# A change to a kernel

A Trainium2 kernel in raw Bass. Each change is traced through the code before it is run; then its result is given, and at the end why.

## The inputs

From the reference program:

~~~python
D_MODEL = 1024
BATCH = 1
SEQ = 512
DEPTH = 1
MEM_LEN = 256
ATT_W = D_MODEL // 2
ATT_HD = 64
ATT_HEADS = ATT_W // ATT_HD
DILATED = ((128, 1), (512, 4), (2048, 16))
BLK = 128
ML_W = D_MODEL // 2
ML_HEADS = 4
ML_HD = ML_W // ML_HEADS
CHUNK = 128
CONV_K = 4
MIX_W = ATT_W + ML_W
SPLITS = [ATT_W, 2 * ATT_W, 3 * ATT_W, 3 * ATT_W + 2 * ML_W, 3 * ATT_W + 3 * ML_W, 3 * ATT_W + 4 * ML_W]
W_IN = 3 * ATT_W + 4 * ML_W + 2 * ML_HEADS
XA_HEADS = 4
XA_HD = D_MODEL // XA_HEADS
D_FF = ((8 * D_MODEL // 3 + 255) // 256) * 256
REL_BUCKETS = 32
REL_MAX_DIST = 2048
ALPHA = (2 * DEPTH) ** 0.25
BETA = (8 * DEPTH) ** -0.25
LN_EPS = 1e-5
NEG = -1e30
kernel_name = 'hymba_dilated_mlstm_macaron_deepnorm'
_drawn_inputs = setup_inputs
def setup_inputs(seed: int = 0) -> dict:
    key = jax.random.key(seed)
    ks = jax.random.split(key, 20)
    f32 = jnp.float32
    nrm = lambda k, shape, scale: jax.random.normal(k, shape, f32) * scale
    return {
        'x': nrm(ks[0], (BATCH, SEQ, D_MODEL), 1.0),
        'mem': nrm(ks[1], (BATCH, MEM_LEN, D_MODEL), 1.0),
        'rel_bias': nrm(ks[2], (REL_BUCKETS, ATT_HEADS), 0.1),
        'ln_g': 1.0 + nrm(ks[3], (DEPTH, 4, D_MODEL), 0.02),
        'ln_b': nrm(ks[4], (DEPTH, 4, D_MODEL), 0.02),
        'ffn_w_gate': nrm(ks[5], (DEPTH, 2, D_MODEL, D_FF), D_MODEL ** -0.5),
        'ffn_w_up': nrm(ks[6], (DEPTH, 2, D_MODEL, D_FF), D_MODEL ** -0.5),
        'ffn_w_down': nrm(ks[7], (DEPTH, 2, D_FF, D_MODEL), BETA * D_FF ** -0.5),
        'w_in': nrm(ks[8], (DEPTH, D_MODEL, W_IN), D_MODEL ** -0.5),
        'conv_w': nrm(ks[9], (DEPTH, CONV_K, 2 * ML_W), CONV_K ** -0.5),
        'conv_b': nrm(ks[10], (DEPTH, 2 * ML_W), 0.02),
        'ig_bias': nrm(ks[11], (DEPTH, ML_HEADS), 0.1),
        'fg_bias': jnp.linspace(3.0, 6.0, ML_HEADS, dtype=f32)[None] + nrm(ks[12], (DEPTH, ML_HEADS), 0.1),
        'ml_norm_g': 1.0 + nrm(ks[13], (DEPTH, ML_W), 0.02),
        'w_out': nrm(ks[14], (DEPTH, MIX_W, D_MODEL), BETA * MIX_W ** -0.5),
        'xq_w': nrm(ks[15], (DEPTH, D_MODEL, D_MODEL), D_MODEL ** -0.5),
        'xkv_w': nrm(ks[16], (DEPTH, D_MODEL, 2 * D_MODEL), D_MODEL ** -0.5),
        'xo_w': nrm(ks[17], (DEPTH, D_MODEL, D_MODEL), BETA * D_MODEL ** -0.5),
    }
def setup_inputs(seed=0):
    import zlib
    import numpy as np
    out = dict(_drawn_inputs(seed))
    spreads = {}
    factors = {'rel_bias': 8.0, 'conv_b': 8.0, 'ig_bias': 8.0, 'ml_norm_g': 8.0}
    for name, (base, spread) in spreads.items():
        noise = np.random.default_rng([zlib.crc32(name.encode()), seed]).standard_normal(out[name].shape)
        drawn = base * np.exp(spread * noise) if base else spread * noise
        out[name] = __import__('jax').numpy.asarray(drawn.astype(out[name].dtype))
    for name, factor in factors.items():
        out[name] = (out[name] * factor).astype(out[name].dtype)
    return out
~~~

## The kernel

This version passes the check below. Parts that the changes do not touch are left out, as marked.

~~~python
import math
from contextlib import ExitStack
import concourse.bass as bass
from concourse import mybir
F32 = mybir.dt.float32
F32R = mybir.dt.float32r
ALU = mybir.AluOpType
ACT = mybir.ActivationFunctionType
AXX = mybir.AxisListType.X
P = 128
LN_EPS = 1e-5
ALPHA = 2 ** 0.25
# ... lines 13 to 23 left out
        self.eng, self.sem, self.base, self.k = eng, sem, 0, 0
# ... lines 25 to 36 left out
def macaron_layer(nc, x, mem_cols, ln_g, ln_b, units, gate_cols, ig_bias, fg_bias, ml_g,
                  bias_by_key, lnm, conv_cols, g_rows, out):
    S, D = x.shape[1], x.shape[2]
    KT = D // P
    NB = S // P
    MB = mem_cols.shape[2] // P
    FT = FFN_TILES
    AH = bias_by_key.shape[0]
    AW = D // 2
    HD = AW // AH
    PAIRS = AH // 2
# ... lines 48 to 53 left out
    NA = AH * NB
    NX = XH * NB
    assert (S, D, MB, MW // MH, KT, HD, CK) == (512, 1024, 2, P, 8, 64, 4)
    assert FT % 3 == 1 and (FT - TAIL) % SPL == 0 and SPL == 2 * RAW
    U_F1 = KT - 4
    U_VA = U_F1 + 3 * FT
    U_QK = U_VA + 4
    U_C0 = U_QK + 2 * PAIRS
# ... lines 62 to 68 left out
    U_XQ = U_XV + KT
    U_XO = U_XQ + KT
    U_F2 = U_XO + KT
    U_END = U_F2 + 3 * FT
    U_FFN = [U_F1, U_F2]
    assert units.shape[0] == U_END and U_END % SPL == 0
    SPLIT_STEPS = [9, 10, 12, 13]
    DOWN = [(U_F1 + 2 * FT, FT, 0), (U_WO, KT, FT), (U_XO, KT, FT + KT), (U_F2 + 2 * FT, FT, FT + 2 * KT)]
    U_CONV = [U_C0, U_C0 + 1, U_C1, U_C1 + 1, U_C2, U_C2 + 1, U_C2 + 2, U_C2 + 3]
    G_QK = NB
    G_C0 = G_QK + 2 * PAIRS
    G_VM = G_C0 + 2
    G_C1 = G_VM + NB
# ... lines 82 to 87 stand in the diff
        start = -(-nc.sbuf_base // 64) * 64
        size = (nc.sbuf_usable_end - start) // 64 * 64 - 64
        ctx.enter_context(nc.sbuf_tensor("slab", [P, (size + start - nc.sbuf_base) // 4], F32))
        cursor = [start]
        def at(name, shape, offset, dt=F32):
            return nc.alloc_sbuf_tensor_at(name, shape, dt, offset=offset)
        def sb(name, shape, dt=F32):
            n = 4
            for s in shape[1:]:
                n *= s
            t = at(name, shape, cursor[0], dt)
            cursor[0] += -(-n // 32) * 32
            assert cursor[0] <= start + size, "SBUF is full"
# ... lines 101 to 110 left out
        nmax = sb("nmax", [P, NA])
        rsum = sb("rsum", [P, NA])
        rinv = sb("rinv", [P, NA])
# ... lines 114 to 130 left out
        hs_at = cursor[0]
        hhi = [at(f"hhi{s}", [P, S], hs_at + s * 4 * KB, F32R) for s in range(SPL)]
        hlo = [at(f"hlo{s}", [P, S], hs_at + s * 4 * KB + 2 * KB, F32R) for s in range(SPL)]
        wg_raw = at("wg_raw", [P, KT, GW], hs_at + 12 * KB)
        va = at("va", [P, NB, AW], hs_at)
        memn = at("memn", [P, KT, MB * P], hs_at)
        gsp = at("gsp", [P, MH, S], hs_at + 8 * KB)
        gdiag = at("gdiag", [P, MH * NB, P], hs_at + 16 * KB)
        wb = [at(f"wb{s}", [P, S], hs_at + (8 + 2 * s) * KB) for s in range(2)]
        lg = [at(f"lg{s}", [P, S], hs_at + (18 + 2 * s) * KB) for s in range(3)]
        cursor[0] += 24 * KB
        ar = cursor[0]
        XTF = [0, ar + 121 * KB // 2]
        xth = [at("xth0", [P, KT, S], ar, F32R), at("xth1", [P, KT, S], ar + 32 * KB, F32R),
               at("xth2", [P, KT, S], ar, F32R), at("xth3", [P, KT, S], XTF[1], F32R)]
        xtl = [at("xtl0", [P, KT, S], ar + 16 * KB, F32R), at("xtl1", [P, KT, S], ar + 48 * KB, F32R),
               at("xtl2", [P, KT, S], ar + 16 * KB, F32R), at("xtl3", [P, KT, S], XTF[1] + 16 * KB, F32R)]
        hb = [at("h0", [P, FT * S], ar + 32 * KB), at("h1", [P, FT * S], ar)]
        eg = [[at(f"eg0_{s}", [P, S], ar + (76 + 2 * s) * KB) for s in range(3)],
              [at(f"eg1_{s}", [P, S], ar + (44 + 2 * s) * KB) for s in range(3)]]
# ... lines 151 to 156 stand in the diff
        ew = [at(f"ew{s}", [P, S], ar + (78 + 2 * s) * KB) for s in range(2)]
        vx = at("vx", [P, NB, MH, P + 1], ar + 82 * KB)
        grow = at("grow", [MH, S], ar + 82 * KB + NB * MH * (P + 1) * 4)
        wg_hi = at("wg_hi", [P, KT, GW], ar + 82 * KB + NB * MH * (P + 1) * 4, F32R)
        wg_lo = at("wg_lo", [P, KT, GW], ar + 82 * KB + NB * MH * (P + 1) * 4 + KT * GW * 4, F32R)
        mth = at("mth", [P, KT, MB * P], ar + 32 * KB, F32R)
        mtl = at("mtl", [P, KT, MB * P], ar + 40 * KB, F32R)
        km = at("km", [P, KT, MB * P], ar + 48 * KB)
        xpt = [at(f"xpt{s}", [P, MB, S], ar + (56 + 4 * s) * KB) for s in range(2)]
        xp = [at(f"xp{s}", [P, MB * P], ar + (64 + s) * KB) for s in range(3)]
        vmem = at("vmem", [P, MB, D], ar + 72 * KB)
        qx = [at(f"qx{s}", [P, S], ar + (80 + 2 * s) * KB) for s in range(4)]
        squares = [at(f"squares{n}", [P, D], ar + (64 if n < 2 else 32) * KB) for n in range(4)]
        centered = [at(f"centered{n}", [P, D], ar + (68 if n < 2 else 36) * KB) for n in range(4)]
        cursor[0] += 185 * KB // 2
        assert cursor[0] <= start + size, (cursor[0], start + size)
        ps = [ctx.enter_context(nc.psum_tensor(f"ps{b}", [P, 512], F32)) for b in range(8)]
        def sem(name):
            return ctx.enter_context(nc.semaphore(name))
# ... lines 176 to 183 left out
        pool_ok = sem("pool_ok")
# ... lines 185 to 187 left out
        unit_used = sem("unit_used")
        hhi_done = sem("hhi_done")
        hlo_done = sem("hlo_done")
        wg_hi_done = sem("wg_hi_done")
        wg_done = sem("wg_done")
        eg_ready = sem("eg_ready")
        h_done = sem("h_done")
        grp_done = sem("grp_done")
        acc_done = sem("acc_done")
        mean_done = sem("mean_done")
        rstd_done = sem("rstd_done")
        ln_done = sem("ln_done")
        out_ready = sem("out_ready")
        xtr_done = sem("xtr_done")
# ... lines 202 to 207 stand in the diff
        fabs_done = sem("fabs_done")
        flog_done = sem("flog_done")
        rows_done = sem("rows_done")
        g_out = sem("g_out")
        gsp_in = sem("gsp_in")
        gcol_ready = sem("gcol_ready")
        acol_done = sem("acol_done")
        emin_done = sem("emin_done")
        lg_ready = sem("lg_ready")
        lg_done = sem("lg_done")
        nmax_done = sem("nmax_done")
        p_done = sem("p_done")
# ... lines 220 to 254 left out
        def _(sp):
# ... lines 256 to 265 left out
            for b in range(NB):
                for h in range(2):
                    c = slice(h * 512, h * 512 + 512)
# ... lines 269 to 272 left out
        def _(pool):
            nc.gpsimd.memset(ident[:, :], 0.0).then_inc(pool_step, 1)
            pool.wait_ge(pool_step, 1)
            nc.gpsimd.affine_select(out=ident[:, :], in_=ident[:, :], compare_op=ALU.not_equal, fill=1.0,
                                    base=0, pattern=[[-1, P]], channel_multiplier=1).then_inc(pool_ok, 1)
            nc.gpsimd.memset(vx[:, :, :, :], 1.0).then_inc(pool_ok, 1)
            pool.wait_ge(lo_done, KT - 2)
            pool.dma_start(wg_raw[:, :, :], gate_cols).then_inc(small_in, 16)
            pool.dma_start(ccol[:, :], conv_cols).then_inc(small_in, 16)
            pool.dma_start(lnm_sb[:, :], lnm).then_inc(small_in, 16)
            pool.dma_start(gbias[:, 0:1], ig_bias.rearrange("a h -> h a")).then_inc(small_in, 16)
            pool.dma_start(gbias[:, 1:2], fg_bias.rearrange("a h -> h a")).then_inc(small_in, 16)
            pool.dma_start(mlg[:, :], ml_g[0].partition_broadcast(P)).then_inc(small_in, 16)
            def load_gb(n):
                pool.dma_start(gb[:, 0, :], ln_g[0, n].partition_broadcast(P)).then_inc(gb_in, 16)
                pool.dma_start(gb[:, 1, :], ln_b[0, n].partition_broadcast(P)).then_inc(gb_in, 16)
            load_gb(0)
            for b in range(NB):
# ... lines 291 to 296 stand in the diff
                pool.dma_start(wb[h % 2][:, :], bias_by_key[h]).then_inc(wb_in[h % 2], 16)
            def bias_masked(h):
                pool.wait_ge(wb_in[h % 2], 16 * (h // 2 + 1))
                nc.gpsimd.tensor_tensor(wb[h % 2][:, :], wb[h % 2][:, :], lnm_sb[:, :], ALU.add).then_inc(wb_ready, 1)
            bias_in(0)
            bias_in(1)
            bias_masked(0)
            bias_masked(1)
            pool.wait_ge(rows_done, 1)
            pool.dma_start(g_rows, grow[:, :]).then_inc(g_out, 16)
            for h in range(2, AH):
                bias_in(h)
                bias_masked(h)
            pool.wait_ge(g_out, 16)
            pool.wait_ge(lg_done, NA)
            pool.dma_start(gsp[:, :, :], g_rows.partition_broadcast(P)).then_inc(gsp_in, 16)
            pool.wait_ge(gsp_in, 16)
            pool.wait_ge(tr_done, NA)
# ... lines 315 to 317 left out
            pool.wait_ge(pv_done, NA)
# ... lines 319 to 325 left out
        def _(pe):
            mm = nc.tensor.matmul
            def need(u, i=None):
                pe.wait_ge(lo_done, lin(u + 1, SPL, i))
            def three(dst, lh, ll, rh, rl, start, stop):
                mm(dst, lh, rh, start=start, stop=False)
                mm(dst, lh, rl, start=False, stop=False)
                return mm(dst, ll, rh, start=False, stop=stop)
            def cols_part(u, dst, xh, xl, k0, k1, rows=slice(None), used=True):
                s = u % SPL
                for k in range(k0, k1):
                    last = three(dst, whi[s][:, k * P:(k + 1) * P], wlo[s][:, k * P:(k + 1) * P],
                                 xh[:, k, rows], xl[:, k, rows], k == 0, k == KT - 1)
                if k1 == KT and used:
                    last.then_inc(unit_used, 1)
# ... lines 341 to 346 left out
            def ffn_up(n):
# ... lines 348 to 356 left out
                if n == 0:
                    for k in range(KT):
                        need(k)
                        for u in range(4):
                            cols = slice(u * P, (u + 1) * P)
                            last = three(ps[u][:, :], whi[k % SPL][:, cols], wlo[k % SPL][:, cols],
                                         xh[:, k, :], xl[:, k, :], k == 0, k == KT - 1)
                        last.then_inc(unit_used, 1)
                else:
                    for half in range(2):
                        pe.wait_ge(xlo_done, NB * 2 + 2 * half + 2)
                        rows = slice(half * 256, half * 256 + 256)
                        for u in range(4):
                            if half == 0:
                                need(u0 + u)
                            cols_part(u0 + u, ps[u][:, rows], xh, xl, 0, KT, rows, half == 1)
                            if half == 0 and u in (1, 2):
# ... lines 374 to 379 left out
            def product(n, k, b, start, stop, halves=(0, 1)):
                u0, nk, h0 = DOWN[n]
                u, s = u0 + k, (h0 + k) % SPL
                for half in halves:
                    c = slice(half * 512, half * 512 + 512)
                    last = three(ps[2 * b + half][:, :], hhi[s][:, b * P:(b + 1) * P],
# ... lines 386 to 391 left out
            def open_block(n, b, k0=0, k1=TAIL, used=False):
                for k in range(k0, k1):
# ... lines 394 to 396 left out
                    if used:
                        last.then_inc(unit_used, 1)
            def down(n, order, first):
                nk = DOWN[n][1]
                def k_tile(k, i=None):
# ... lines 402 to 407 left out
                    last.then_inc(unit_used, 1)
# ... lines 409 to 418 left out
                for b in range(NB):
                    for half in range(2):
                        end = b == NB - 1 and half == 1
                        for k in range(nk - TAIL, nk):
                            if b == 0 and half == 0:
                                need_both(n, k)
                            last = product(n, k, b, False, k == nk - 1, (half,))
                            if end:
                                last.then_inc(unit_used, 1)
# ... lines 428 to 431 left out
            def rows_block(u0, b, dst, xh, xl):
                for t in range(4):
# ... lines 434 to 441 left out
                    if b == NB - 1:
                        last.then_inc(unit_used, 1)
                if b < NB - 1:
                    last.then_inc(grp_done, 1)
            def warm(count):
                for _ in range(count):
                    mm(ps[7][:, 0:P], ident[:, :], ident[:, :], start=True, stop=True)
            pe.wait_ge(pool_ok, 1)
            warm(14)
            ffn_up(0)
            down(0, (3, 1, 2, 0), lambda b: pe.wait_ge(h_done, {3: 1, 1: FT - 2, 2: FT - 1, 0: FT}[b]))
            xh, xl = xth[1], xtl[1]
            for b in range(NB):
                if b in (1, 2):
                    transpose_rows(1, b + 1)
                pe.wait_ge(xlo_done, b + 1)
                rows_block(U_VA, b, ps[2 * b][:, :], xh, xl)
            pe.wait_ge(wg_done, 1)
# ... lines 460 to 469 stand in the diff
            def gate_columns():
                pe.wait_ge(rows_done, 1)
                for c in range(NB):
                    nc.tensor.transpose(ps[5][:, c * MH:(c + 1) * MH], r_a[:, c * P:(c + 1) * P], ident[0:MH, 0:MH])
                    last = nc.tensor.transpose(ps[5][:, 16 + c * MH:16 + (c + 1) * MH], r_f[:, c * P:(c + 1) * P],
                                               ident[0:MH, 0:MH])
# ... lines 476 to 491 stand in the diff
                    pe.wait_ge(pt_done, n - 1)
                if n >= 11 and n % 8 == 3:
                    pe.wait_ge(mt_ev, (n - 11) // 8 + 1)
                for j in range(n % NB + 1):
                    last = nc.tensor.transpose(ps[2 + n % 2][:, j * P:(j + 1) * P],
                                               lg[n % 3][:, j * P:(j + 1) * P], ident[:, :])
                last.then_inc(tr_done, 1)
            def values(n):
                h, i = divmod(n, NB)
                pe.wait_ge(pt_done, n + 1)
                if n == 1:
                    pe.wait_ge(acol_done, 1)
# ... lines 504 to 506 left out
                for j in range(i + 1):
                    last = mm(ps[4 + n % 2][:, 0:HD], pt[n % PTS][:, j * P:(j + 1) * P],
                              va[:, j, h * HD:(h + 1) * HD], start=j == 0, stop=j == i)
                last.then_inc(pv_done, 1)
            def transpose_o(t):
                if t < PAIRS:
                    pe.wait_ge(o_done, 2 * NB * (t + 1))
                    pe.wait_ge(pt_done, min(8 * t + 10, NA))
                else:
                    pe.wait_ge(hn_done, t - PAIRS + 1)
                if t:
                    pe.wait_ge(mt_ev, t)
                o = ob[t % 2 if t < PAIRS else t - PAIRS]
# ... lines 520 to 522 left out
            def attention(n):
                if 2 <= n < NA + 2:
                    transpose_p(n - 2)
                if n < NA and n % 8:
                    logits(n)
                if 3 <= n < NA + 3:
                    values(n - 3)
                if n < NA and n % 8 == 0:
                    logits(n)
            for n in range(NA):
                q = 2 + n // 4
                quarter = (U_QK + q, G_QK + q, 2 * (n % 4), 2 * (n % 4) + 2)
                if n % 8 == 0:
                    project(*quarter)
                attention(n)
                if n % 8 == 4 and n >= 12:
                    transpose_o((n - 12) // 8)
                if n == 2:
                    gate_columns()
# ... lines 542 to 548 stand in the diff
                rows_group(U_VM, G_VM, b)
            transpose_o(PAIRS - 1)
            rows_group(U_VM, G_VM, 3)
            def kq(h, j):
                s = NB * h + j
                if j == 0:
                    pe.wait_ge(conv_out, 2 * h + 2)
                if s < 2:
                    pe.wait_ge(lg_done, NA)
                else:
                    pe.wait_ge(st_done, s - 1)
                mm(ps[j % 2][:, 0:S - j * P], qk[(2 * h + 1) % 4][:, j * P:(j + 1) * P],
                   qk[(2 * h) % 4][:, j * P:S], start=True, stop=True).then_inc(kq_done, 1)
# ... lines 562 to 568 stand in the diff
                    pe.wait_ge(fin1_done, h)
                for i in range(NB):
                    c = 256 * (i % 2)
                    for j in range(i + 1):
                        slot = (NA + NB * h + j) % PTS
                        last = mm(ps[4 + i // 2][:, c:c + P + 1], pt[slot][:, (i - j) * P:(i - j + 1) * P],
                                  vx[:, j, h, :], start=j == 0, stop=j == i)
                last.then_inc(mpv_done, 1)
# ... lines 577 to 583 stand in the diff
                cols_part(U_XK + t, ps[6 + t % 2][:, 0:MB * P], mth, mtl, 0, KT)
            for h in range(MH):
                kq(h, 0)
                kq(h, 1)
                if h == 0:
                    project(U_C1, G_C1)
                elif h == 1:
                    project(U_C2, G_C2)
                elif h == 3:
                    mem_key(2)
                kq(h, 2)
                kq(h, 3)
                if h == 0:
                    project(U_C1 + 1, G_C1 + 1)
                    rows_group(U_OM, G_OM, 0)
                elif h == 1:
                    project(U_C2 + 1, G_C2 + 1)
                elif h == 3:
                    mem_key(3)
                numerators(h)
                if h == 0:
                    for b in range(1, NB):
                        rows_group(U_OM, G_OM, b)
                elif h == 1:
                    project(U_C2 + 2, G_C2 + 2)
                    project(U_C2 + 3, G_C2 + 3)
                elif h == 2:
# ... lines 611 to 613 left out
            for h in range(MH - 1):
                mem_key(5 + h)
                transpose_o(PAIRS + h)
            def first(b):
                if b == 3:
                    pe.wait_ge(xk_ev, KT)
                elif b == 0:
                    pe.wait_ge(st_done, NB * MH)
                elif b == 2:
# ... lines 623 to 628 left out
            for k in range(KT):
# ... lines 630 to 633 left out
                for b in range(MB):
                    for half in range(2):
                        c = slice(half * 512, half * 512 + 512)
                        last = three(ps[2 * b + half][:, :], mth[:, k, b * P:(b + 1) * P],
                                     mtl[:, k, b * P:(b + 1) * P], whi[u % SPL][:, c], wlo[u % SPL][:, c],
                                     k == 0, k == KT - 1)
                last.then_inc(unit_used, 1)
# ... lines 641 to 649 left out
            for n in range(NX + 4):
# ... lines 651 to 661 left out
                elif n == NX - NB:
# ... lines 663 to 665 left out
                if n < NX:
                    h, i = divmod(n, NB)
# ... lines 668 to 673 left out
                    for c in range(2):
                        last = mm(ps[n % 2][:, 0:MB * P], qx[(2 * h + c) % 4][:, i * P:(i + 1) * P],
                                  km[:, 2 * h + c, :], start=c == 0, stop=c == 1)
                    last.then_inc(xl_ready, 1)
                if n >= 6 and (n - 6) % NB < 2:
                    h, c = divmod(n - 6, NB)
# ... lines 680 to 683 left out
                    for b in range(MB):
                        last = mm(ps[4 + c][:, :], vmem[:, b, (2 * h + c) * P:(2 * h + c + 1) * P],
# ... lines 686 to 690 left out
                elif n < NX:
# ... lines 692 to 695 left out
                elif n == NX:
                    pe.wait_ge(xe_done, NX)
                    open_block(2, 0, 0, 2)
                elif n == NX + 1:
# ... lines 700 to 704 left out
        def _(act):
            step = Steps(act, a_step)
            def fn(*a, **k):
                return nc.scalar.activation(*a, **k)
            def split(c, i=None):
# ... lines 710 to 712 left out
                if i is not None or c >= SPL:
                    act.wait_ge(unit_used, lin(c - SPL + 1, SPL, i))
                fn(whi[c % SPL][:, :], raw[c % RAW][:, :], ACT.Copy).then_inc(hi_done, 1)
            def split_act(n, k, src, i=None):
                u0, nk, h0 = DOWN[n]
                if i is not None or k >= SPL:
                    act.wait_ge(unit_used, lin(u0 + k - SPL + 1, SPL, i))
                fn(hhi[(h0 + k) % SPL][:, :], src, ACT.Copy).then_inc(hhi_done, 1)
            def x_hi(n, b):
                act.wait_ge(xtr_done, NB * (n - 1) + b + 1)
                for h in range(2):
                    fn(xth[n][:, 4 * h:4 * h + 4, b * P:(b + 1) * P],
                       ps[2 * b + h][:, :].rearrange("p (k c) -> p k c", k=4), ACT.Copy).then_inc(xhi_done, 1)
            def inv_std(n, b):
                act.wait_ge(mean_done, NB * n + b + 1)
                step.link(fn(squares[n][:, :], xn[:, b, :], ACT.Square, bias=nmean[:, b:b + 1],
                             accum_out=sqsum[:, b:b + 1]))
                step.link(fn(rstd[:, b:b + 1], sqsum[:, b:b + 1], ACT.Ln, scale=1.0 / D, bias=eps_col[:, 0:1]))
                fn(rstd[:, b:b + 1], rstd[:, b:b + 1], ACT.Exp, scale=-0.5).then_inc(rstd_done, 1)
# ... lines 732 to 741 left out
            def ffn_up(n):
                u0 = U_FFN[n]
                act.preload_act_table_set("exp_and_others")
                def tile(f, i=None):
                    split(u0 + 2 * f + AHEAD, i)
                    act.wait_ge(unit_used, lin(u0 + 2 * f + 1, SPL, i) if n or f >= 2 or i is not None else KT)
                    if i is not None or n or f >= 3:
                        act.wait_ge(h_done, lin(FT * n + f - 2, 3, i))
                    fn(eg[n][f % 3][:, :], ps[2 * (f % 3)][:, :], ACT.Tanh, scale=0.5).then_inc(eg_ready, 1)
# ... lines 751 to 753 left out
                if n == 0:
                    act.wait_ge(small_in, 16 * SMALL)
                    fn(wg_hi[:, :, :], wg_raw[:, :, :], ACT.Copy).then_inc(wg_hi_done, 1)
# ... lines 757 to 795 left out
            def split_opening(k):
                act.wait_ge(raw_in[k % RAW], 16 * (k // RAW + 1))
                fn(xth[0][:, k, :], raw[k % RAW][:, 0:S], ACT.Copy).then_inc(xhi_done, 1)
                if k >= SPL:
                    act.wait_ge(unit_used, k - SPL + 1)
                fn(whi[k % SPL][:, 0:512], raw[k % RAW][:, S:], ACT.Copy).then_inc(hi_done, 1)
# ... lines 802 to 805 left out
            def evacuate(g, dst, ready, value, func=ACT.Copy, scale=1.0, bank=None):
                act.wait_ge(ready, value)
                src = ps[6 + g % 2 if bank is None else bank][:, :]
                if len(dst.shape) == 3:
                    src = src.rearrange("p (h c) -> p h c", h=dst.shape[1])
                fn(dst, src, func, scale=scale).then_inc(pj_ev, 1)
            def va_block(b):
                ready = (grp_done, b + 1) if b < 3 else (unit_used, U_VA + 4)
                evacuate(b, va[:, b, :], *ready, bank=2 * b)
            split(U_VA + 4)
            va_block(0)
            split(U_VA + 5)
            va_block(1)
            x_hi(1, 3)
            va_block(2)
            split(U_VA + 6)
            split(U_VA + 7)
# ... lines 823 to 830 stand in the diff
                evacuate(G_CONV[t], craw[t % 2][:, CK - 1:], unit_used, U_CONV[t] + 1)
            def conv_tanh(t):
# ... lines 833 to 844 stand in the diff
                act.wait_ge(acol_done, 1)
                fn(emin[:, :, :], ps[5][:, 16:32].rearrange("p (b c) -> p b c", b=NB), ACT.Exp)\
                    .then_inc(emin_done, 1)
            def probs(n):
                w = (n % NB + 1) * P
                act.wait_ge(nmax_done, n + 1)
                fn(lg[n % 3][:, 0:w], lg[n % 3][:, 0:w], ACT.Exp, bias=nmax[:, n:n + 1],
                   accum_out=rsum[:, n:n + 1]).then_inc(p_done, 1)
            def p_copy(n):
                w = (n % NB + 1) * P
                act.wait_ge(tr_done, n + 1)
                if n >= PTS:
                    act.wait_ge(pv_done, n - PTS + 1)
                fn(pt[n % PTS][:, 0:w], ps[2 + n % 2][:, 0:w], ACT.Copy).then_inc(pt_done, 1)
            def mt_copy(t):
# ... lines 860 to 873 stand in the diff
                if n == 2:
                    exp_min()
                if n % 4 == 2:
                    split(U_QK + 2 + n // 4 + AHEAD)
            conv_tanh(0)
            conv_tile(1)
            p_copy(NA - 2)
            split(U_VM + 4)
            def vm_block(b):
                ready = (grp_done, 3 + b + 1) if b < 3 else (unit_used, U_VM + 4)
                evacuate(G_VM + b, vx[:, b, :, 0:P], *ready)
            def om_block(b):
                ready = (grp_done, 6 + b + 1) if b < 3 else (unit_used, U_OM + 4)
                evacuate(G_OM + b, om[:, b, :], *ready, func=ACT.Tanh, scale=0.5)
            act.wait_ge(pool_ok, 2)
            vm_block(0)
            p_copy(NA - 1)
# ... lines 891 to 894 left out
            mt_copy(PAIRS - 1)
# ... lines 896 to 898 left out
            def weights(h, j):
# ... lines 900 to 906 left out
                last = fn(ew[j % 2][:, 0:P], gdiag[:, s, :], ACT.Exp, scale=-1.0, bias=acol[:, j, h:h + 1])
                if j < NB - 1:
                    last = fn(ew[j % 2][:, P:S - j * P], gsp[:, h, (j + 1) * P:S], ACT.Exp, scale=-1.0,
                              bias=acol[:, j, h:h + 1])
                last.then_inc(e_done, 1)
            def head_std(h0, h1):
                act.wait_ge(hvar_done, h1)
                step.link(fn(hrs[:, h0:h1, :], hmv[:, h0:h1, :, 1], ACT.Ln, bias=eps_col[:, 0:1]))
                fn(hrs[:, h0:h1, :], hrs[:, h0:h1, :], ACT.Exp, scale=-0.5).then_inc(hr_done, 1)
            def mem_hi(b):
                act.wait_ge(mem_in, 16)
                fn(mth[:, 4 * b:4 * b + 4, :], memn[:, 4 * b:4 * b + 4, :], ACT.Copy).then_inc(mhi_done, 1)
            def key_tile(t):
                act.wait_ge(unit_used, U_XK + t + 1)
                fn(km[:, t, :], ps[6 + t % 2][:, 0:MB * P], ACT.Copy).then_inc(xk_ev, 1)
# ... lines 922 to 924 left out
            conv_tile(2)
# ... lines 926 to 928 left out
            conv_tile(3)
# ... lines 930 to 942 left out
            conv_tile(4)
# ... lines 944 to 947 left out
            conv_tile(5)
            conv_tanh(5)
            split(U_C2 + 2 + AHEAD)
            conv_tile(6)
            split(U_C2 + 3 + AHEAD)
            conv_tile(7)
# ... lines 954 to 977 left out
            for h in range(MH - 1):
                split(U_XK + 5 + h + AHEAD)
                key_tile(5 + h)
                mt_copy(PAIRS + h)
# ... lines 982 to 990 left out
            act.wait_ge(unit_used, U_XV + KT)
            for b in range(MB):
                for h in range(2):
                    fn(vmem[:, b, h * 512:(h + 1) * 512], ps[2 * b + h][:, :], ACT.Copy).then_inc(xv_ev, 1)
            def query(t):
                act.wait_ge(unit_used, U_XQ + t + 1)
                fn(qx[t % 4][:, :], ps[6 + t % 2][:, :], ACT.Copy, scale=XSCALE).then_inc(xq_ev, 1)
# ... lines 998 to 1001 left out
            for n in range(NX + 5):
                if n % 2 == 0 and 2 <= n <= 12:
                    query(1 + n // 2)
                if 2 <= n < NX + 2:
                    h, i = divmod(n - 2, NB)
# ... lines 1007 to 1009 left out
                    fn(xpt[h % 2][:, :, i * P:(i + 1) * P],
                       ps[2 + n % 2][:, 0:MB * P].rearrange("p (b c) -> p b c", b=MB), ACT.Copy).then_inc(xt_ev, 1)
                if n < NX:
# ... lines 1013 to 1015 left out
                    fn(xp[n % 3][:, :], ps[n % 2][:, 0:MB * P], ACT.Exp, bias=nmax[:, n:n + 1],
# ... lines 1017 to 1019 left out
                if n >= 7 and (n - 7) % NB < 2:
                    h, c = divmod(n - 7, NB)
                    t = 2 * h + c
                    act.wait_ge(xo_ready, t + 1)
                    fn(mt[2][:, t * S:(t + 1) * S], ps[4 + c][:, :], ACT.Copy).then_inc(mt_ev, 1)
# ... lines 1025 to 1031 left out
        def _(dve):
            v = nc.vector
            step = Steps(dve, v_step)
            def split(c, i=None):
# ... lines 1036 to 1038 left out
                v.tensor_tensor(wlo[c % SPL][:, :], raw[c % RAW][:, :], whi[c % SPL][:, :].bitcast(F32),
                                ALU.subtract).then_inc(lo_done, 1)
            def split_act(n, k, src, i=None):
# ... lines 1042 to 1044 left out
                v.tensor_tensor(hlo[s][:, :], src, hhi[s][:, :].bitcast(F32), ALU.subtract).then_inc(hlo_done, 1)
            def x_lo(n, b):
                for h in range(2):
                    dve.wait_ge(xhi_done, KT + 2 * (NB * (n - 1) + b) + h + 1)
                    blk = (slice(None), slice(4 * h, 4 * h + 4), slice(b * P, (b + 1) * P))
                    last = v.tensor_tensor(xtl[n][blk], ps[2 * b + h][:, :].rearrange("p (k c) -> p k c", k=4),
                                           xth[n][blk].bitcast(F32), ALU.subtract)
                last.then_inc(xlo_done, 1)
            def norm(n, b):
                for h in range(2):
                    if b < NB - 1 or h == 0:
                        dve.wait_ge(acc_done, (2 * NB - 1) * n + 2 * b + h + 1)
                    else:
                        dve.wait_ge(unit_used, DOWN[n][0] + DOWN[n][1])
                    if n == 0 and h == 0:
                        dve.wait_ge(x_in[b], 16)
                    half = xn[:, b, h * 512:(h + 1) * 512]
                    step.inc(v.scalar_tensor_tensor(out=half, in0=half, scalar=ALPHA, in1=ps[2 * b + h][:, :],
# ... lines 1063 to 1074 left out
                else:
                    for h in range(2):
                        c = slice(h * 512, h * 512 + 512)
# ... lines 1078 to 1084 left out
            def ffn_up(n):
                u0 = U_FFN[n]
                def tile(f, i=None):
# ... lines 1088 to 1093 left out
                    dve.wait_ge(unit_used, lin(u0 + 2 * f + 2, SPL, i) if n or f or i is not None else KT)
# ... lines 1095 to 1099 left out
                if n == 0:
                    dve.wait_ge(wg_hi_done, 1)
                    v.tensor_tensor(wg_lo[:, :, :], wg_raw[:, :, :], wg_hi[:, :, :].bitcast(F32), ALU.subtract)\
# ... lines 1103 to 1142 left out
                    x_lo(n + 1, 2)
            step.link(v.memset(eps_col[:, :], LN_EPS))
            for k in range(KT):
                dve.wait_ge(xhi_done, k + 1)
                v.tensor_tensor(xtl[0][:, k, :], raw[k % RAW][:, 0:S], xth[0][:, k, :].bitcast(F32), ALU.subtract)
                dve.wait_ge(hi_done, k + 1)
                v.tensor_tensor(wlo[k % SPL][:, 0:512], raw[k % RAW][:, S:], whi[k % SPL][:, 0:512].bitcast(F32),
                                ALU.subtract).then_inc(lo_done, 1)
            ffn_up(0)
            ffn_down(0)
            split(U_VA + 4)
            split(U_VA + 5)
# ... lines 1155 to 1160 stand in the diff
            split(U_QK + 4)
            dve.wait_ge(f_ready, 1)
            step.link(v.tensor_scalar(r_f[:, :], r_f[:, :], gbias[:, 1:2], None, ALU.add))
# ... lines 1164 to 1169 stand in the diff
            step.link(v.tensor_tensor_scan(r_sum[:, :], r_one[:, :], r_f[:, :], 0.0, ALU.mult, ALU.add))
            dve.wait_ge(ig_done, 1)
            step.link(v.tensor_tensor(r_a[:, :], r_ig[:, :], r_sum[:, :], ALU.subtract))
            step.link(v.tensor_tensor_scan(grow[:, :], r_a[:, :], r_a[:, :], 0.0, ALU.max, ALU.max))
# ... lines 1174 to 1179 stand in the diff
                dve.wait_ge(lg_ready, n + 1)
                if i == 0:
                    dve.wait_ge(wb_ready, h + 1)
                if n >= 3:
                    dve.wait_ge(tr_done, n - 2)
                v.scalar_tensor_tensor(out=lg[n % 3][:, 0:w], in0=ps[n % 2][:, 0:w], scalar=HD ** -0.5,
                                       in1=wb[h % 2][:, S - w:S], op0=ALU.mult, op1=ALU.add).then_inc(lg_done, 1)
                dve.wait_ge(lg_done, n + 1)
                v.tensor_reduce(nmax[:, n:n + 1], lg[n % 3][:, 0:w], AXX, ALU.max, negate=True).then_inc(nmax_done, 1)
            def divide(n):
                h, i = divmod(n, NB)
                p = h // 2
                dve.wait_ge(pv_done, n + 1)
                if n % 8 == 0 and p >= 2:
                    dve.wait_ge(ot_done, p - 1)
                step.link(v.reciprocal(rinv[:, n:n + 1], rsum[:, n:n + 1]))
                v.tensor_scalar(ob[p % 2][:, i, (h % 2) * HD:(h % 2 + 1) * HD], ps[4 + n % 2][:, 0:HD],
                                rinv[:, n:n + 1], None, ALU.mult).then_inc(o_done, 1)
# ... lines 1198 to 1204 stand in the diff
                    last = v.scalar_tensor_tensor(out=y[:, :], in0=r[:, j:j + S], scalar=ccol[:, KT * j + c:KT * j + c + 1],
                                                  in1=y[:, :], op0=ALU.mult, op1=ALU.add)
                    if j < CK - 1:
                        step.link(last)
                last.then_inc(conv_y, 1)
            def silu(t):
                y, e = cy[t % 2], craw[t % 2][:, CK - 1:]
                dve.wait_ge(conv_tanh_done, t + 1)
                if t >= 4:
                    dve.wait_ge(kq_done, NB * (t // 2 - 1))
# ... lines 1215 to 1221 stand in the diff
                    dve.wait_ge(gcol_ready, 1)
                    v.tensor_copy(acol[:, :, :], ps[5][:, 0:16].rearrange("p (b c) -> p b c", b=NB))\
                        .then_inc(acol_done, 1)
                if n % 4 == 2:
                    split(U_QK + 2 + n // 4 + AHEAD)
                if n == 29:
                    conv(0)
            divide(NA - 3)
            silu(0)
            conv(1)
            split(U_VM + 4)
            divide(NA - 2)
            split(U_VM + 5)
            divide(NA - 1)
            silu(1)
# ... lines 1237 to 1243 stand in the diff
                w = S - j * P
                dve.wait_ge(kq_done, s + 1)
                dve.wait_ge(e_done, s + 1)
                if s < PTS:
                    dve.wait_ge(pv_done, NA + s - PTS + 1)
                else:
                    dve.wait_ge(mpv_done, (s - PTS) // NB + 1)
                v.scalar_tensor_tensor(out=pt[(NA + s) % PTS][:, 0:w], in0=ps[j % 2][:, 0:w], scalar=float(P) ** -0.5 / 4,
                                       in1=ew[j % 2][:, 0:w], op0=ALU.mult, op1=ALU.mult).then_inc(st_done, 1)
            def gated(h):
                dve.wait_ge(mpv_done, h + 1)
                if h == 0:
                    dve.wait_ge(emin_done, 1)
                    dve.wait_ge(om_done, NB)
                if h >= 2:
                    dve.wait_ge(unit_used, U_XK)
# ... lines 1260 to 1288 left out
            def head_norm(h):
# ... lines 1290 to 1292 left out
                for i in range(NB):
                    step.inc(v.tensor_scalar(o[:, i, :], o[:, i, :], hmv[:, h, i, 0:1], hrs[:, h, i:i + 1],
                                             ALU.subtract, ALU.mult))
# ... lines 1296 to 1298 left out
            def mem_lo(b):
                dve.wait_ge(mhi_done, b + 1)
                rows = slice(4 * b, 4 * b + 4)
                v.tensor_tensor(mtl[:, rows, :], memn[:, rows, :], mth[:, rows, :].bitcast(F32), ALU.subtract)\
# ... lines 1303 to 1408 left out
def kernel(**inputs):
# ... lines 1410 to 1425 left out
    def rows(m):
        return [m[k * P:(k + 1) * P, :] for k in range(m.shape[0] // P)]
    def ffn(n, first):
        g, u, d = a['ffn_w_gate'][0, n], a['ffn_w_up'][0, n], a['ffn_w_down'][0, n]
        return [cols(m, f) for f in range(first, g.shape[1] // P) for m in (g, u)] + rows(d)
# ... lines 1431 to 1440 left out
    units += [cols(xkv, t) for t in range(dim // P)] + rows(a['w_out'][0]) + rows(xkv[:, dim:])
    units += [cols(a['xq_w'][0], t) for t in range(dim // P)] + rows(a['xo_w'][0]) + ffn(1, 0)
# ... lines 1443 to 1462 left out
~~~

## The check

Each version is built for the chip and then run in the instruction-level simulator with its race detector on. The run must end, and the outputs must be finite and agree with the reference within bounds. A version can fail by a data race, a semaphore race, a deadlock, NaN or inf, wrong values, a read of memory that it has not written, or a refusal by the build. The simulator fills memory that was never written with NaN and refuses most reads of bytes that still belong to an earlier tile. The race detector takes semaphore waits and drains, with what follows from them, as order. Queue order serves between TensorE's matmuls and transposes, except in the row-tile case below; on another engine it does not order a compute instruction's write after an earlier compute instruction's read, whatever the distance. It also counts as data races, when nothing orders them, two engines on one PSUM bank and 32-partition quadrant, reads included; two matmuls from different row tiles of one tiling mode into one bank and quadrant; and two Pool instructions in which different Q7 cores both read or both write the same 16 partitions, the cores being counted from each operand's start partition. A wait on an engine's compute instruction covers its earlier compute instructions. Most reads of SBUF or PSUM bytes last written under another tensor's name are refused, padding included.

## Change 1, to the kernel above

~~~diff
--- before.py
+++ after.py
@@ -82,6 +82,8 @@
     G_OM = G_C1 + 2
     G_C2 = G_OM + NB
     G_CONV = [G_C0, G_C0 + 1, G_C1, G_C1 + 1, G_C2, G_C2 + 1, G_C2 + 2, G_C2 + 3]
+    def evacuated(g):
+        return g + 1 if g < G_QK else g + 1 - 2 * PAIRS
     ctx = ExitStack()
     with ctx:
         KB = 1024
@@ -151,6 +153,12 @@
         mt = [None, at("mt1", [P, KT * S], ar), at("mt2", [P, KT * S], ar + 32 * KB)]
         r_ig, r_f, r_a, r_e, r_one, r_sum = (at(f"gate_row{s}", [MH, S], ar + (2 + 2 * s) * KB) for s in range(6))
         qk = [at(f"qk{s}", [P, S], ar + (16 + 2 * s) * KB) for s in range(4)]
+        heads_at = [[ar + (24 + 2 * t) * KB for t in range(4)] + [ar + 78 * KB, ar + 80 * KB],
+                    [ar + (16 + 2 * t) * KB for t in range(4)] + [hs_at + 12 * KB, hs_at + 14 * KB]]
+        qs = [[at(f"qs{s}_{e}", [P, S], heads_at[s][e], F32R) for e in range(2)] for s in range(2)]
+        kh = [[at(f"kh{s}_{e}", [P, S], heads_at[s][2 + e], F32R) for e in range(2)] for s in range(2)]
+        kl = [[at(f"kl{s}_{e}", [P, S], heads_at[s][4 + e], F32R) for e in range(2)] for s in range(2)]
+        kl_zero = [[at(f"kl_zero{s}_{e}", [P, S], heads_at[s][4 + e]) for e in range(2)] for s in range(2)]
         om = at("om", [P, NB, MW], ar + 24 * KB)
         pt = [at(f"pt{s}", [P, S], ar + (64 + 2 * s) * KB) for s in range(PTS)]
         ob = [at(f"ob{s}", [P, NB, P], ar + (74 + 2 * s if s < 2 else 52 + 2 * s) * KB) for s in range(MH)]
@@ -202,6 +210,9 @@
         xhi_done = sem("xhi_done")
         xlo_done = sem("xlo_done")
         pj_ev = sem("pj_ev")
+        head_hi_done = sem("head_hi_done")
+        head_lo_done = sem("head_lo_done")
+        kl_zeroed = sem("kl_zeroed")
         grow_ready = sem("grow_ready")
         f_ready = sem("f_ready")
         ig_done = sem("ig_done")
@@ -291,6 +302,12 @@
                 pool.dma_start(xn[:, b, :], x[0, b * P:(b + 1) * P, :]).then_inc(x_in[b], 16)
             pool.wait_ge(small_in, 16 * SMALL)
             pool.wait_ge(unit_used, U_VA)
+            pool.wait_ge(pool_ok, 2)
+            for s in range(2):
+                for e in range(2):
+                    other = slice(HD - e * HD, P - e * HD)
+                    nc.gpsimd.memset(kl_zero[s][e][other, :], 0.0).then_inc(kl_zeroed, 1)
+                    pool.wait_ge(kl_zeroed, 2 * s + e + 1)
             def bias_in(h):
                 if h >= 2:
                     pool.wait_ge(lg_done, NB * (h - 1))
@@ -460,10 +477,19 @@
             for k in range(KT):
                 last = three(ps[1][0:GW, :], wg_hi[:, k, :], wg_lo[:, k, :], xh[:, k, :], xl[:, k, :], k == 0, k == KT - 1)
             last.then_inc(grow_ready, 1)
+            def bank_free(g):
+                p, t = divmod(g - 2 - G_QK, 2)
+                if g < G_QK + 2:
+                    pe.wait_ge(pj_ev, NB)
+                elif p < PAIRS:
+                    pe.wait_ge(head_hi_done, 6 * p + (2, 6)[t])
+                    pe.wait_ge(head_lo_done, 4 * p + (2, 4)[t])
+                else:
+                    pe.wait_ge(pj_ev, evacuated(g - 2))
             def project(u, g, k0=0, k1=KT):
                 if k0 == 0:
                     need(u)
-                    pe.wait_ge(pj_ev, g if g == G_QK else g - 1)
+                    bank_free(g)
                 cols_part(u, ps[6 + g % 2][:, :], xh, xl, k0, k1)
             project(U_QK, G_QK)
             project(U_QK + 1, G_QK + 1)
@@ -476,16 +502,20 @@
                 last.then_inc(gcol_ready, 1)
             def logits(n):
                 h, i = divmod(n, NB)
-                p = h // 2
-                if n % (2 * NB) == 0:
-                    pe.wait_ge(pj_ev, G_QK + 2 * p + 2)
+                p, e = divmod(h, 2)
+                if i == 0:
+                    pe.wait_ge(head_hi_done, 6 * p + 4 + 2 * e)
+                    pe.wait_ge(head_lo_done, 4 * p + 3 + e)
+                if n == 0:
+                    pe.wait_ge(kl_zeroed, 4)
                 if n == 1:
                     pe.wait_ge(ig_done, 1)
                 if n >= 2:
                     pe.wait_ge(lg_done, n - 1)
-                rows = slice((h % 2) * HD, (h % 2) * HD + HD)
-                mm(ps[n % 2][:, 0:(i + 1) * P], qk[(2 * p) % 4][rows, i * P:(i + 1) * P],
-                   qk[(2 * p + 1) % 4][rows, 0:(i + 1) * P], start=True, stop=True).then_inc(lg_ready, 1)
+                w = (i + 1) * P
+                q = qs[p % 2][e][:, i * P:w]
+                mm(ps[n % 2][:, 0:w], q, kh[p % 2][e][:, 0:w], start=True, stop=False)
+                mm(ps[n % 2][:, 0:w], q, kl[p % 2][e][:, 0:w], start=False, stop=True).then_inc(lg_ready, 1)
             def transpose_p(n):
                 pe.wait_ge(p_done, n + 1)
                 if n >= 2:
@@ -542,7 +572,7 @@
                 if n % 8:
                     project(*quarter)
             def rows_group(u0, g, b):
-                pe.wait_ge(pj_ev, g + b - 1)
+                bank_free(g + b)
                 rows_block(u0, b, ps[6 + (g + b) % 2][:, :], xh, xl)
             for b in range(3):
                 attention(NA + b)
@@ -562,7 +592,7 @@
             def numerators(h):
                 pe.wait_ge(st_done, NB * (h + 1))
                 if h == 0:
-                    pe.wait_ge(pj_ev, G_VM + NB)
+                    pe.wait_ge(pj_ev, evacuated(G_VM + NB - 1))
                     pe.wait_ge(pool_ok, 2)
                     pe.wait_ge(o_done, NA)
                 else:
@@ -577,7 +607,7 @@
             def mem_key(t):
                 if t == 0:
                     pe.wait_ge(mlo_done, 2)
-                    pe.wait_ge(pj_ev, G_C2 + 4)
+                    pe.wait_ge(pj_ev, evacuated(G_C2 + 3))
                 elif t >= 2:
                     pe.wait_ge(xk_ev, t - 1)
                 need(U_XK + t)
@@ -823,8 +853,16 @@
             va_block(3)
             act.wait_ge(grow_ready, 1)
             fn(r_f[:, :], ps[1][32:GW, :], ACT.Copy).then_inc(f_ready, 1)
-            def qk_tile(t):
-                evacuate(G_QK + t, qk[t % 4][:, :], unit_used, U_QK + t + 1)
+            def half(e):
+                return slice(e * HD, e * HD + HD)
+            def q_hi(p):
+                act.wait_ge(unit_used, U_QK + 2 * p + 1)
+                for e in range(2):
+                    fn(qs[p % 2][e][half(e), :], ps[6 + G_QK % 2][half(e), :], ACT.Copy).then_inc(head_hi_done, 1)
+            def k_hi(p, e):
+                act.wait_ge(unit_used, U_QK + 2 * p + 2)
+                for d in (e, 1 - e):
+                    fn(kh[p % 2][e][half(d), :], ps[7 - G_QK % 2][half(e), :], ACT.Copy).then_inc(head_hi_done, 1)
             def conv_tile(t):
                 if t >= 2:
                     act.wait_ge(conv_out, t - 1)
@@ -833,12 +871,13 @@
                 act.wait_ge(conv_y, t + 1)
                 fn(craw[t % 2][:, CK - 1:], cy[t % 2][:, :], ACT.Tanh, scale=0.5).then_inc(conv_tanh_done, 1)
             split(U_QK + 4)
-            qk_tile(0)
+            q_hi(0)
             act.wait_ge(fabs_done, 1)
             step.link(fn(r_e[:, :], r_e[:, :], ACT.Exp, scale=-1.0))
             fn(r_e[:, :], r_e[:, :], ACT.Ln, bias=1.0).then_inc(flog_done, 1)
             split(U_QK + 5)
-            qk_tile(1)
+            k_hi(0, 0)
+            k_hi(0, 1)
             act.preload_act_table_set("exp_and_others")
             def exp_min():
                 act.wait_ge(gcol_ready, 1)
@@ -860,14 +899,16 @@
                 act.wait_ge(ot_done, t + 1)
                 fn(mt[1][:, t * S:(t + 1) * S], ps[3][:, :], ACT.Copy).then_inc(mt_ev, 1)
             for n in range(NA):
-                if n % 4 == 0:
-                    t = 1 + n // 4
-                    if 2 <= t < 2 * PAIRS:
-                        qk_tile(t)
-                    elif t >= 2:
-                        conv_tile(t - 2 * PAIRS)
+                if n % 8 == 4 and n < NA - 4:
+                    q_hi(n // 8 + 1)
+                elif n % 8 == 0 and n:
+                    k_hi(n // 8, 0)
+                elif n == NA - 4:
+                    conv_tile(0)
                 if n >= 2:
                     p_copy(n - 2)
+                if n % 8 == 1 and n > 1:
+                    k_hi(n // 8, 1)
                 if n % 8 == 4 and n >= 12:
                     mt_copy((n - 12) // 8)
                 probs(n)
@@ -1155,6 +1196,17 @@
             x_lo(1, 3)
             split(U_VA + 6)
             split(U_VA + 7)
+            def half(e):
+                return slice(e * HD, e * HD + HD)
+            def q_lo(p):
+                for e in range(2):
+                    dve.wait_ge(head_hi_done, 6 * p + 1 + e)
+                    v.tensor_tensor(qs[p % 2][e][half(1 - e), :], ps[6 + G_QK % 2][half(e), :],
+                                    qs[p % 2][e][half(e), :].bitcast(F32), ALU.subtract).then_inc(head_lo_done, 1)
+            def k_lo(p, e):
+                dve.wait_ge(head_hi_done, 6 * p + 3 + 2 * e)
+                v.tensor_tensor(kl[p % 2][e][half(e), :], ps[7 - G_QK % 2][half(e), :],
+                                kh[p % 2][e][half(e), :].bitcast(F32), ALU.subtract).then_inc(head_lo_done, 1)
             for s in range(2):
                 step.link(v.memset(craw[s][:, 0:CK - 1], 0.0))
             step.link(v.memset(r_one[:, :], 1.0))
@@ -1164,6 +1216,7 @@
             v.scalar_tensor_tensor(out=r_e[:, :], in0=r_f[:, :], scalar=-1.0, in1=r_f[:, :],
                                    op0=ALU.mult, op1=ALU.max).then_inc(fabs_done, 1)
             v.tensor_scalar(r_ig[:, :], ps[1][0:MH, :], gbias[:, 0:1], None, ALU.add).then_inc(ig_done, 1)
+            q_lo(0)
             dve.wait_ge(flog_done, 1)
             step.link(v.scalar_tensor_tensor(out=r_f[:, :], in0=r_f[:, :], scalar=0.0, in1=r_e[:, :],
                                              op0=ALU.min, op1=ALU.subtract))
@@ -1174,6 +1227,8 @@
             v.scalar_tensor_tensor(out=r_f[:, :], in0=r_sum[:, :], scalar=-1.0, in1=grow[:, :],
                                    op0=ALU.mult, op1=ALU.subtract).then_inc(rows_done, 1)
             split(U_QK + 5)
+            k_lo(0, 0)
+            k_lo(0, 1)
             def logits(n):
                 h, i = divmod(n, NB)
                 w = (i + 1) * P
@@ -1198,7 +1253,7 @@
             def conv(t):
                 c = t // 2 + MH * (t % 2)
                 y, r = cy[t % 2], craw[t % 2]
-                dve.wait_ge(pj_ev, G_CONV[t] + 1)
+                dve.wait_ge(pj_ev, evacuated(G_CONV[t]))
                 step.link(v.tensor_scalar(y[:, :], r[:, 0:S], ccol[:, c:c + 1],
                                           ccol[:, CK * KT + c:CK * KT + c + 1], ALU.mult, ALU.add))
                 for j in range(1, CK):
@@ -1215,7 +1270,13 @@
                 v.scalar_tensor_tensor(out=qk[t % 4][:, :], in0=e, scalar=1.0, in1=y[:, :],
                                        op0=ALU.add, op1=ALU.mult).then_inc(conv_out, 1)
             for n in range(NA):
+                if n % 8 == 0 and n:
+                    k_lo(n // 8, 0)
                 logits(n)
+                if n % 8 == 1 and n > 1:
+                    k_lo(n // 8, 1)
+                elif n % 8 == 4 and n < NA - 4:
+                    q_lo(n // 8 + 1)
                 if n >= 3:
                     divide(n - 3)
                 if n == 2:
@@ -1237,7 +1298,7 @@
             split(U_VM + 6)
             split(U_VM + 7)
             def sigmoid_om(b):
-                dve.wait_ge(pj_ev, G_OM + b + 1)
+                dve.wait_ge(pj_ev, evacuated(G_OM + b))
                 v.tensor_scalar(om[:, b, :], om[:, b, :], 1.0, 0.5, ALU.add, ALU.mult).then_inc(om_done, 1)
             def weigh(h, j):
                 s = NB * h + j
~~~

### Trace

1. The hunks, in order.
- `evacuated(g)`: new `pj_ev` count, 8 lower from `G_QK` on.
- New F32R tiles `qs`, `kh`, `kl` and F32 aliases `kl_zero`, each [128, 512], 2 KB. Set 0: qs ar+24, 26; kh ar+28, 30; kl ar+78, 80. Set 1: qs ar+16, 18; kh ar+20, 22; kl hs_at+12, 14.
- Semaphores `head_hi_done`, `head_lo_done`, `kl_zeroed`.
- Pool: four half memsets of `kl_zero`.
- PE: `bank_free`, `project`, two-matmul `logits` with K=128, `rows_group`, `numerators`, `mem_key`.
- ACT: `qk_tile` replaced by `q_hi`, `k_hi` (ps[6], ps[7]), new loop placement.
- DVE: `q_lo`, `k_lo`, new `pj_ev` values in `conv`, `sigmoid_om`.

2. Constants. HD=64, AH=8, PAIRS=4, NA=32, G_QK=4, G_C0=12, G_VM=14, G_C1=18, G_OM=20, G_C2=24. `G_QK % 2` is 0, so q sits in ps[6] and k in ps[7], matching `ps[6 + g % 2]`.

3. `pj_ev`. Four `va_block` give 4; the eight `qk_tile` increments are gone. `evacuated(12)`=5 is `conv_tile(0)`. `numerators`: old 18, new `evacuated(17)`=10. `mem_key`: old 28, new 20. `sigmoid_om(0)`: old 21, new 13. Each is old minus 8, so consistent.

4. `bank_free`. g=4, 5: `pj_ev` 4. g=6: p=0, t=0, hi 2 and lo 2, both q copies and both `q_lo`. g=7: hi 6, lo 4, all of k. g=12: p=3, t=0, hi 20, lo 14. g=13: hi 24, lo 16. g=14: `evacuated(12)`=5. ACT counts per pair q, q, k, k, k, k; DVE q, q, k, k. The numbers fit.

5. Arithmetic. For e=0, `qs` holds q_hi in rows 0:64 and q_lo in 64:128; `kh` holds k_hi in both halves; `kl` holds k_lo in rows 0:64 and zero in 64:128. The sum is q_hi·k_hi + q_lo·k_hi + q_hi·k_lo, the three-term split. For e=1, `other` is slice(0, 64) and `k_lo` writes 64:128, the mirror image. `logits` at i=0, e=0 waits hi 6p+4, lo 4p+3; e=1 waits 6p+6, 4p+4. All operands are covered. The values are right.

6. Do ACT and DVE meet on one PSUM bank and quadrant in `q_hi`/`q_lo`? ACT copy e=0 reads ps[6][0:64] (hi 1), copy e=1 reads ps[6][64:128] (hi 2). `q_lo` e=0 waits hi 1 and reads quadrants 0-1 while ACT can only be on 2-3. e=1 waits hi 2. Closed by `6 * p + 1 + e`.

7. The same question for `k_hi`/`k_lo`. `k_hi(0, 0)` issues two copies:
- d=0: writes `kh[0][0][0:64]`, reads `ps[7][half(0)]`, hi becomes 3.
- d=1: writes `kh[0][0][64:128]`, reads `ps[7][half(0)]` again, hi becomes 4.

The source is `half(e)` in both. `k_lo(0, 0)` has `dve.wait_ge(head_hi_done, 6 * p + 3 + 2 * e)`, which is 3, and then reads `ps[7 - G_QK % 2][half(e), :]`, partitions 0:64 of bank 7. The wait covers the d=0 copy only, so the d=1 copy may still be reading those quadrants.

Does an earlier DVE wait imply hi 4? DVE before it: `q_lo(0)` (hi 2), `flog_done` 1 (ACT Ln, before `k_hi`), `ig_done`, `split(U_QK + 5)`. That split's wait lines are left out; its ACT partner `split(U_QK + 5)` precedes `k_hi(0, 0)` on ACT, so a wait on it cannot cover a later copy. ACT's d=1 copy waits on `unit_used` U_QK+2 only, which does not follow from `k_lo`. Neither instruction is ordered before the other.

The Trainium skill, page "PSUM — Partial Sum Buffer", states that a ScalarE read with a VectorE read of one bank and quadrant raises the collision error, and the check counts it, reads included. This is a data race.

`k_lo(0, 1)` waits hi 5, while the copy giving hi 6 reads ps[7][64:128]: the same fault. It repeats for p=1, 2, 3 with waits 9/11, 15/17, 21/23 against copies 10/12, 16/18, 22/24.

8. The zero halves are written as `kl_zero` and read as `kl`. The check refuses most reads of bytes last written under another tensor's name. In `logits(0)` the second matmul reads `kl[0][0][:, 0:128]`; rows 64:128 were last written by `nc.gpsimd.memset(kl_zero[s][e][other, :], 0.0)` and never under `kl`. By the stated rule this read is refused. It waits lo 3, so it comes after `k_lo(0, 0)`; and hi 4, so it comes after both racing instructions of step 7.

9. Are the memsets ordered after earlier users? ar+78..82 overlaps `eg[0][1]`, `eg[0][2]`; hs_at+12..16 overlaps `hhi[3]`, `hlo[3]` and `wg_raw`. `pool.wait_ge(unit_used, U_VA)` follows the last down matmul, which reads `hhi`/`hlo` and depends on all h tiles, hence on the `eg` reads and on DVE's earlier `wg_lo` read of `wg_raw`. Those dependency lines are partly left out. `va` takes hs_at+0..8 and `wb` 8..12, so no overlap. `pool_ok` 2 and `kl_zeroed` serialise the Pool instructions. No fault shows here.

10. Reuse of sets. `q_hi(2)` at n=12 waits `unit_used` for unit U_QK+4, projected through n=11, after logits 0..7 on PE; set 0 is free. `k_hi(2, 0)` at n=16 likewise. `silu(0)` writes `qk[0]` at ar+16 (`qs[1][0]`) after DVE `logits(31)` waited `lg_ready` 32. `om`, `ew` and `gsp` (after `lg_done` NA) come later. These close.

11. Deadlock? PE n=0: `project` g=6 needs hi 2, lo 2; `q_lo(0)` precedes `flog_done`. `logits(0)` needs `k_lo(0, 0)`, which needs only projection 5. At n=8 PE projects g=8 (hi 8, lo 6, from n=4), then `logits(8)` needs hi 10, lo 7, issued at the head of n=8 on both engines, with unit U_QK+3 finished at n=7. `project` g=9 at n=12 needs hi 12, lo 8 from n=9. No cycle.

12. Legality. `q_lo` has one PSUM input and one SBUF input on the same partitions, with the output shifted by 64; `k_hi` d=1 shifts partitions on ACT. The passing code has an ACT shift from ps[1][32:GW] to `r_f`; for a 64-partition shift on DVE output the Trainium skill does not say, so a refusal by the build remains a small possibility. No space is added, as all tiles alias.

13. Weighing. The bank 7 conflict between `k_lo(0, 0)` and the second copy of `k_hi(0, 0)` has no ordering on any schedule and both instructions precede the second matmul of `logits(0)`, where the `kl_zero`/`kl` name refusal would fall. The forecast is a data race first, with the refused read as runner-up.

Verdict before the run: it fails with a data race (chance of passing: 4 in 100).

### Result

The version failed with a data race.

~~~text
PsumBankConflict: PSUM bank conflict (core 0): DVE READ(ps7) and the earlier Activation READ(ps7) both use PSUM bank 7, partitions 0-31, and nothing orders them: the earlier instruction is Activation instruction #164 and engine DVE is only synchronized with Activation instructions through #163.
Prior Instruction I-4992 : ACT Activation out=[dt.float32r@kh0_0_143_set+32768:[[512, 64], [1, 512]]] in=[dt.float32@ps7_set:[[512, 64], [1, 512]], 0, 1, 0] func=ActivationFunctionType.Copy  update:S[head_hi_done]++1
Current Instruction I-6375 : DVE TensorTensor wait:S[head_hi_done]>=3 out=[dt.float32r@kl0_0_147_set:[[512, 64], [1, 512]]] in=[dt.float32@ps7_set:[[512, 64], [1, 512]], dt.float32@kh0_0_143_set:[[512, 64], [1, 512]]] op=AluOpType.subtract  update:S[head_lo_done]++1
Prior Instruction Traceback:
  File 
~~~

## Trying a fix

Step 7 found this: Activation #164 is the `d=1` copy of `k_hi(0, 0)`, while `head_hi_done` >= 3 reaches only #163. Every `k_lo` must count both copies, so one more. Step 8's name fault needs zeros rewritten as `kl`, hence the DVE lines.

~~~diff
--- before.py
+++ after.py
@@ -508,5 +508,5 @@
                     pe.wait_ge(head_lo_done, 4 * p + 3 + e)
                 if n == 0:
-                    pe.wait_ge(kl_zeroed, 4)
+                    pe.wait_ge(kl_zeroed, 8)
                 if n == 1:
                     pe.wait_ge(ig_done, 1)
@@ -1205,5 +1205,5 @@
                                     qs[p % 2][e][half(e), :].bitcast(F32), ALU.subtract).then_inc(head_lo_done, 1)
             def k_lo(p, e):
-                dve.wait_ge(head_hi_done, 6 * p + 3 + 2 * e)
+                dve.wait_ge(head_hi_done, 6 * p + 4 + 2 * e)
                 v.tensor_tensor(kl[p % 2][e][half(e), :], ps[7 - G_QK % 2][half(e), :],
                                 kh[p % 2][e][half(e), :].bitcast(F32), ALU.subtract).then_inc(head_lo_done, 1)
@@ -1228,4 +1228,9 @@
                                    op0=ALU.mult, op1=ALU.subtract).then_inc(rows_done, 1)
             split(U_QK + 5)
+            dve.wait_ge(kl_zeroed, 4)
+            for s in range(2):
+                for e in range(2):
+                    z = kl_zero[s][e][half(1 - e), :]
+                    v.tensor_tensor(kl[s][e][half(1 - e), :], z, z, ALU.subtract).then_inc(kl_zeroed, 1)
             k_lo(0, 0)
             k_lo(0, 1)
~~~

Waits of 6p+4 and 6p+6 cover both copies from each half of bank 7, and both counts come without help from `k_lo`, so no cycle arises. DVE rewrites the zeros in place under `kl` after Pool's four increments; its own raise `kl_zeroed` to 8, which the first logits await. No space is added. The main risks are the in-place read through an alias and a hidden race in left-out lines; a pass is likelier than not. Chance of passing: 77 in 100.

The patched version passed the check.

The run confirms that no race on bank 7 is left once `k_lo` waits for `6 * p + 4 + 2 * e`; it was not run on a chip. The raised wait cures that fault and gives up only the overlap of `k_lo` with the second copy. The four DVE subtractions rewrite the zeros under `kl`; no run tested that hunk alone, nor showed the refusal it guards against. They leave the same zeros in the same bytes, so that hunk serves only the check's rule on names. `q_lo` needs no change, as each half has one copy. That both counts come without help from `k_lo` holds for the first pair only. For a later pair, `k_hi(p, 0)` needs a projection that waits for the `k_lo` calls of the pair before, and `k_hi(p, 1)` comes after `probs(8 * p)`, which needs `k_lo(p, 0)`. Still no cycle arises, because no count needs the `k_lo` that waits for it.

## Why change 1 failed

The rule comes from the message and from the Trainium skill, page "PSUM — Partial Sum Buffer": two engines may not use one bank and quadrant at once, reads included. That page measured colliding readers mostly getting wrong data, so the values could be wrong on a chip too when the two reads overlap. Before the change, `qk_tile` made ACT the only reader of a key projection in that bank.

The trace in hindsight. Step 7 decided it: it counted hi 3 and hi 4 for the two copies and found the wait of 3. It leaned on the left-out waits of DVE `split`, and the message bears it out there. Step 12's doubt about the partition-shifted output of `q_lo` is settled for the build and simulator, which accepted it; that settles nothing about the chip. Step 8's refused read never showed: the race ended the first run, and the patched version rewrites the zeros under `kl` before the read.

To carry over. When a change brings a second engine to a PSUM bank and quadrant that another engine uses, to read or to write, count every instruction of both engines there. Each pair across the engines must be ordered one way or the other. A wait that covers only the instruction whose output is needed is not enough while a later one on the same bank and quadrant may still run.
